# A change to a kernel

A Trainium2 kernel in raw Bass. Each change is traced through the code before it is run; then its result is given, and at the end why.

## The inputs

From the reference program:

~~~python
D_MODEL = 1024
BATCH = 1
SEQ = 256
DEPTH = 2
DEC_BATCH = 1
DEC_SEQ = 32
PAST_LEN = 256
CHUNK = 64
N_AB_LAYERS = (DEPTH + 1) // 2
N_RET_LAYERS = DEPTH // 2
EPS = 1e-6
GLA_HEADS = 4
GLA_DK = 64
GLA_DV = 128
GLA_QK = GLA_HEADS * GLA_DK
A_WIDTH = GLA_HEADS * GLA_DV
GLA_GATE_RANK = 16
GLA_TAU = 16.0
A_COLS = 2 * GLA_QK + A_WIDTH + GLA_GATE_RANK + A_WIDTH
A_SPLITS = [GLA_QK, 2 * GLA_QK, 2 * GLA_QK + A_WIDTH, 2 * GLA_QK + A_WIDTH + GLA_GATE_RANK]
RWKV_HEADS = 8
RWKV_N = 64
B_WIDTH = RWKV_HEADS * RWKV_N
RWKV_DECAY_LORA = 64
RWKV_A_LORA = 64
RWKV_GATE_LORA = 128
RWKV_GN_EPS = 64e-5
B_COLS = 3 * B_WIDTH + RWKV_DECAY_LORA + RWKV_A_LORA + RWKV_GATE_LORA
B_SPLITS = [B_WIDTH, 2 * B_WIDTH, 3 * B_WIDTH, 3 * B_WIDTH + RWKV_DECAY_LORA,
            3 * B_WIDTH + RWKV_DECAY_LORA + RWKV_A_LORA]
RET_HEADS = 4
RET_DK = D_MODEL // RET_HEADS
RET_DV = 2 * D_MODEL // RET_HEADS
RET_QK = RET_HEADS * RET_DK
RET_V = RET_HEADS * RET_DV
D_FF = 2816
~~~

The reference program's inputs, by name, type and shape:

~~~text
x_prompt: float32 [1, 256, 1024]
x_sample: float32 [1, 32, 1024]
state_gla: float32 [1, 1, 4, 64, 128]
state_rwkv: float32 [1, 1, 8, 64, 64]
state_shift: float32 [1, 1, 1, 1792]
state_ret: float32 [1, 1, 4, 256, 512]
norm_mix: float32 [2, 1024]
norm_ffn: float32 [2, 1024]
norm_final: float32 [1024]
ab_w_in: float32 [1, 1024, 3344]
ab_w_out: float32 [1, 1024, 1024]
gla_w_gate2: float32 [1, 16, 256]
gla_b_gate: float32 [1, 256]
gla_norm: float32 [1, 128]
rwkv_mu: float32 [1, 1792]
rwkv_w0: float32 [1, 512]
rwkv_w2: float32 [1, 64, 512]
rwkv_a0: float32 [1, 512]
rwkv_a2: float32 [1, 64, 512]
rwkv_g2: float32 [1, 128, 512]
rwkv_k_k: float32 [1, 512]
rwkv_k_a: float32 [1, 512]
rwkv_r_k: float32 [1, 8, 64]
rwkv_gn_g: float32 [1, 512]
rwkv_gn_b: float32 [1, 512]
ret_w_in: float32 [1, 1024, 6144]
ret_gn_g: float32 [1, 2048]
ret_gn_b: float32 [1, 2048]
ret_w_out: float32 [1, 2048, 1024]
ffn_w1: float32 [1, 1024, 2816]
ffn_w3: float32 [1, 1024, 2816]
ffn_w2: float32 [1, 2816, 1024]
moe_router: float32 [1, 1024, 8]
moe_w1: float32 [1, 8, 1024, 2816]
moe_w3: float32 [1, 8, 1024, 2816]
moe_w2: float32 [1, 8, 2816, 1024]
~~~

## The kernel

This version passes the check below. Parts that the changes do not touch are left out, as marked.

~~~python
from contextlib import ExitStack
import numpy as np
import concourse.bass as bass
from concourse import mybir
from concourse.alu_op_type import AluOpType as ALU
ACT = mybir.ActivationFunctionType
F32 = mybir.dt.float32
I32 = mybir.dt.int32
AX_X = mybir.AxisListType.X
P = 128
D, KD = 1024, 8
TP, TS = 256, 32
# ... lines 13 to 15 left out
GROUPS = [(0, 128), (128, 128), (256, 32)]
DFF = 2816
KF = DFF // P
NEXP = 8
QA, KA, VA, GA, OGA = 0, 256, 512, 1024, 1040
B0 = 1552
RB, KB, VB, LORA = B0, B0 + 512, B0 + 1024, B0 + 1536
RING = 3
RINGX = 6
# ... lines 25 to 31 stand in the diff
    at, n = {}, 0
    for name, w in (("ident", 128), ("ones", 128), ("heads", 128), ("incl_t", 256), ("strict_incl_t", 256),
                    ("strict", 128), ("scan", T), ("chunk", 4), ("ident64", 64), ("cos", T), ("sin", T),
                    ("ret_mask", 4 * 256), ("ret_k", 3 * 4), ("ret_q", 4 * 32), ("cols", 128), ("before", 128)):
# ... lines 36 to 70 left out
    put("cols", np.tile(np.arange(P)[None], (P, 1)))
# ... lines 72 to 84 left out
class Tally:
    def __init__(self, sem, name=""):
        self.sem, self.name, self.base, self.k, self.i, self.per = sem, name, 0, 0, None, 0
    def enter(self, i, per):
        self.base, self.k, self.i, self.per = self.base + self.k, 0, i, per
# ... lines 90 to 97 left out
    def made(self, ins, n=1):
        ins.then_inc(self.sem, n)
        self.k += n
        return ins
    def wait(self, eng, d=0):
        eng.wait_ge(self.sem, self.value(d))
    def next(self, eng, n=1):
        self.k += n
        eng.wait_ge(self.sem, self.value())
    def link(self, eng, ins):
# ... lines 108 to 114 stand in the diff
    rw_plain rw_state_put rw_tok rw_bkx rw_scores rw_scored rw_q rw_squared rw_power rw_grown rw_grow rw_evac
    rw_akv rw_x rw_gh rw_ghs rw_bonus rw_mn rw_z rw_yi rw_mns rw_state rw_step rw_zs rw_ys rw_final rw_y
    rw_mean rw_root shifts_turned mixed abo_added ffn_silu ffn_made ffn_added ret_osb ret_mean ret_osq ret_var
    ret_evac ret_root ret_vturned ret_rotated ret_kturned ret_scores ret_vtok ret_ktok ret_states ret_att
    ret_state_in ret_o ret_stated_p ret_stated_s reto_added ret_done logits frames_turned picked placed
# ... lines 120 to 126 stand in the diff
RW_PER = dict(unit_used=3, rw_evac=3, rw_ksq=1, rw_ksum=1, rw_state_in=1, rw_state_turned=1, rw_feats=1, rw_turned=3,
              rw_plain=1, rw_state_put=1, rw_tok=3, rw_bkx=3, rw_scores=3, rw_scored=3, rw_q=1, rw_squared=12, rw_power=12,
              rw_grow=12, rw_grown=12, rw_akv=1, rw_x=1, rw_gh=1, rw_ghs=1, rw_mn=3, rw_z=1, rw_yi=1, rw_mns=3, rw_step=8,
              rw_state=9, rw_zs=1, rw_ys=1, rw_final=1, rw_y=1, rw_mean=1, rw_ysq=1, rw_var=1, rw_bonus=1, rw_kroot=1,
              rw_yis=1, rw_out=1, rw_centred=1, rw_root=1, dve_chain=17)
FFN_PER = dict(unit_used=6, first_block=6, ffn_made=6, ffn_silu=6)
DOWN_PER = dict(unit_used=3)
# ... lines 134 to 140 stand in the diff
def program(nc, a, o):
    with ExitStack() as ctx:
        layer0 = ExitStack()
        def sb(name, shape, where=ctx, dt=F32):
            return where.enter_context(nc.sbuf_tensor(name, shape, dt))
        ps = ctx.enter_context(nc.psum_tensor("ps", [P, 8, 512], F32))
        sem = {}
        for name in SEMAPHORES.split():
            sem[name] = ctx.enter_context(nc.semaphore(name))
        x_arrived = [ctx.enter_context(nc.semaphore(f"expert_weights_arrived_{s}")) for s in range(RINGX)]
        arrived = [ctx.enter_context(nc.semaphore(f"weights_arrived_{s}")) for s in range(RING)]
        ring = sb("ring", [P, RING, KD * 256])
        const = sb("const", [P, const_layout()[1]])
        rows = sb("rows", [P, 2, P])
# ... lines 155 to 161 left out
        def K(name, lo=0, n=None):
            at, w = const_layout()[0][name]
            return const[:, at + lo:at + (w if n is None else lo + n)]
# ... lines 165 to 231 left out
        R = ExitStack()
# ... lines 233 to 247 left out
        X = ExitStack()
        xring = sb("xring", [P, RINGX, 3 * D], X)
        htok = sb("htok", [P, 3, D], X)
        top = sb("top", [P, 3, 8], X)
        topi = sb("topi", [P, 3, 8], X, mybir.dt.uint32)
        topf = sb("topf", [P, 3, 8], X)
        prob = sb("prob", [P, 3, NEXP], X)
        pick = sb("pick", [P, 3, NEXP + 1], X)
        gate = sb("gate", [P, 3, NEXP], X)
        place = sb("place", [P, 3, NEXP + 1], X)
        small = sb("small", [P, 16], X)
        counts = sb("counts", [P, NEXP], X)
        rounds = sb("rounds", [1, 2], X, I32)
# ... lines 261 to 272 stand in the diff
        final_row = hT[0:1, :, :].rearrange("p k t -> p (k t)")[:, 0:D]
        final_w = yT[:, :, :].rearrange("p k t -> p (k t)")[:, 0:D]
        giveT = hT[0:CAP, KD - 1, :]
        yq = yT[0:TILES, :, :].rearrange("p k t -> p (k t)")[:, D:D + 512]
        FINAL_BANKS = (4, 1, 6)
# ... lines 278 to 285 stand in the diff
        X1, X3, X2 = (a[n][0].rearrange("e (k p) n -> e p k n", p=P) for n in ("moe_w1", "moe_w3", "moe_w2"))
        def norm_columns(r):
            return [V("norm_mix", 0, 8), V("norm_ffn", 0, 8), V("norm_mix", 8, 8), V("norm_ffn", 8, 8)][r]
        def count_rounds(eng):
            return eng.value_load(rounds[0:1, 0:1], min_val=1, max_val=MAX_ROUNDS)
        block = ctx.enter_context(nc.Block())
        @block.sync
        def _(sp):
            used = Tally(sem["unit_used"], "unit_used")
            unit = [0, None, 0]
            def load(parts):
                sent, i, per = unit
                if sent >= RING or i is not None:
                    need = max(sent - RING + 1, 1)
                    sp.wait_ge(sem["unit_used"], need if i is None else i * per + need)
                slot = sent % RING
                for n, (dst, src) in enumerate(parts):
                    sp.dma_start(dst(slot), src).then_inc(arrived[slot], 16)
# ... lines 304 to 306 left out
            sp.dma_start(const[:, 0:256], a["const"][:, 0:256]).then_inc(sem["in_ones"], 16)
            for g in range(2):
                sp.dma_start(xrow[:, g, :], a["x_prompt"][0, g * P:(g + 1) * P, :]).then_inc(sem["in_x"], 16)
            sp.dma_start(xrow[0:TS, 2, :], a["x_sample"][0]).then_inc(sem["in_x"], 16)
            for n, (name, _w) in enumerate(ROWS):
# ... lines 312 to 317 left out
                sp.dma_start(rows[at % P:at % P + w, at // P, :], src.rearrange("(j p) -> j p", p=P)).then_inc(sem["in_rows"], 16)
# ... lines 319 to 368 left out
            sp.wait_ge(sem["slot_free"], RINGX)
            sp.wait_ge(sem["ret_stored"], 32 * 4)
            def half_weights(e, turn, h, parts):
                for q in parts:
                    slot = q % RINGX
                    if (h, q) != (0, 8):
                        sp.wait_ge(sem["slot_free"], turn * TAKEN + (12 * h + q + (2 if (h, q) == (0, 7) else 1)))
                    if q < 8:
                        dst = xring[:, slot, 0:2 * HALF * P].rearrange("p (k n) -> p k n", k=2)
                        src = (X3 if q >= 4 else X1)[bass.ds(e, 1), :, q % 4 * 2:q % 4 * 2 + 2, HALF * P * h:HALF * P * (h + 1)][0]
                    else:
                        k0 = 3 * (q - 8)
                        n = min(3, HALF - k0)
                        dst = xring[:, slot, 0:n * D].rearrange("p (k n) -> p k n", k=n)
# ... lines 383 to 389 stand in the diff
                half_weights(e, turn, 0, range(6, 12))
                half_weights(e, turn, 1, range(12))
                half_weights(sp.snap((turn + 1) % NEXP), turn + 1, 0, range(6))
            half_weights(NEXP - 1, last, 0, range(6, 12))
            half_weights(NEXP - 1, last, 1, range(12))
        @block.tensor
        def _(pe):
            t = {n: Tally(s, n) for n, s in sem.items()}
            unit = [0, None, 0]
            def take():
                k, i, per = unit
                v = 16 * (k // RING + 1)
                pe.wait_ge(arrived[k % RING], v if i is None else i * (16 * per // RING) + v)
                unit[0] += 1
                return k % RING
# ... lines 405 to 411 left out
            def enter(i, per, units):
                for n, p in per.items():
                    t[n].enter(i, p)
                unit[1:] = [i, units]
# ... lines 416 to 424 left out
                    ins = nc.tensor.matmul(ps[:, 7, 0:T], K("ones"), yT[:, k, :], start=k == 0, stop=k == KD - 1)
                t["square_sums"].made(ins)
            pe.wait_ge(sem["in_ones"], 16)
            pe.wait_ge(sem["in_x"], 48)
            for k in range(KD):
                if k >= 4:
                    pe.wait_ge(sem["x_copied"], k - 3)
                for g, (g0, n) in enumerate(GROUPS):
                    ins = nc.tensor.transpose(ps[:, 2 + k % 4, g0:g0 + n], xrow[0:n, g, k * P:(k + 1) * P], K("ident")[0:n, 0:n])
                t["x_turned"].made(ins)
            pe.wait_ge(sem["in_rows"], 16 * len(ROWS))
            nc.tensor.transpose(ps[:, 0, 0:91], rows[0:91, 0, :], K("ident")[0:91, 0:91])
# ... lines 437 to 460 left out
            t["lora_out"].wait(pe)
# ... lines 462 to 464 left out
            with pe.Fori(0, 2) as i:
                enter(i, GLA_PER, 6)
                for b in range(4):
                    if b >= 2:
                        t["gla_evac"].wait(pe, b - 1)
# ... lines 470 to 477 left out
                t["gla_evac"].wait(pe)
                for g, (g0, n) in enumerate(GROUPS):
                    for j, src in enumerate((gf[:, 3, g0:g0 + n], gx[:, 2, g0:g0 + n], gx[:, 3, g0:g0 + n])):
                        ins = nc.tensor.transpose(ps[0:n, 4 + g, j * P:(j + 1) * P], src, K("ident"))
# ... lines 482 to 505 left out
                nc.tensor.matmul(ps[:, 3, 0:T], K("ones"), go[:, 0, :], start=True, stop=True)
# ... lines 507 to 533 left out
                        ins = nc.tensor.transpose(ps[0:n, 5 + g, j * P:(j + 1) * P], src[:, g0:g0 + n], K("ident"))
# ... lines 535 to 649 left out
                    ins = nc.tensor.transpose(ps[:, 2 + s2, 0:P], rst[:, slot, :], K("ident"))
# ... lines 651 to 728 left out
                    ins = nc.tensor.matmul(ps[:, 7, 0:T], K("ones"), ro[:, j, :], start=j == 0, stop=j == 3)
# ... lines 730 to 733 left out
                    ins = nc.tensor.matmul(ps[:, 6, 0:T], K("ones"), rosq[:, j, :], start=j == 0, stop=j == 3)
                t["ret_var"].made(ins)
            def head(first):
                for b in range(12):
                    if b >= 2:
                        t["ret_evac"].wait(pe, b - 1)
# ... lines 740 to 746 left out
                    if b == 8:
                        t["ret_evac"].wait(pe, 8)
# ... lines 749 to 752 left out
                                ins = nc.tensor.transpose(ps[0:n, 4 + g, j * P:(j + 1) * P], rvf[:, j, g0:g0 + n], K("ident"))
# ... lines 754 to 757 left out
                                ins = nc.tensor.transpose(ps[0:n, 2 + g // 2, (2 * (g % 2) + j) * P:(2 * (g % 2) + j + 1) * P], rrot[:, 2 + j, g0:g0 + n], K("ident"))
# ... lines 759 to 792 left out
            for half in range(2):
                for kh in range(2):
                    for j in (2 * half, 2 * half + 1):
# ... lines 796 to 804 left out
                        if j == 1 and kh == 0:
                            ret_var()
                            t["ret_done"].wait(pe, 1)
            pe.wait_ge(sem["reto_added"], 8)
            norm()
            for g, (g0, n) in enumerate(GROUPS):
                for k in range(KD):
                    if g == 0:
                        t["normed"].next(pe)
                    ins = nc.tensor.matmul(ps[0:n, 0, 8 * g:8 * g + 8], hT[:, k, g0:g0 + n], w_router[:, k, :], start=k == 0, stop=k == KD - 1)
                if g == 0:
                    t["slot_free"].made(ins, RINGX)
            t["logits"].made(ins)
            for g, (g0, n) in enumerate(GROUPS):
                for k in range(KD):
                    ins = nc.tensor.transpose(ps[0:n, 1 + 2 * g + k // 4, (k % 4) * P:(k % 4 + 1) * P], hT[:, k, g0:g0 + n], K("ident"))
            t["frames_turned"].made(ins)
# ... lines 822 to 829 stand in the diff
            t["frames_tok"].next(pe)
            for g, (g0, n) in enumerate(GROUPS):
                for k in range(KD):
                    ins = nc.tensor.transpose(ps[0:n, 1 + 2 * g + k // 4, (k % 4) * P:(k % 4 + 1) * P], xT[:, k, g0:g0 + n], K("ident"))
            t["x_turned"].made(ins)
            pe.wait_ge(sem["final_dmas"], 16)
            pe.wait_ge(sem["x_copied"], KD + 1)
# ... lines 837 to 863 stand in the diff
                        for c in range(nb):
                            for x in range(2):
                                k = q % 4 * 2 + x
# ... lines 867 to 875 stand in the diff
                for k in range(0, HALF, 2):
                    pair = range(k, min(k + 2, HALF))
                    if k in (0, 4, 8):
# ... lines 879 to 919 stand in the diff
                    ins = nc.tensor.matmul(ps[0:n, FINAL_BANKS[g] + c, :], giveT[:, g0:g0 + n], yx[:, 512 * c:512 * c + 512], start=True, stop=True)
                t["x_out"].made(ins)
        @block.scalar
        def _(act):
            t = {n: Tally(s, n) for n, s in sem.items()}
            A = nc.scalar.activation
            def enter(i, per):
                for n, p in per.items():
                    t[n].enter(i, p)
# ... lines 929 to 951 left out
            act.wait_ge(sem["x_copied"], KD)
# ... lines 953 to 990 left out
            with act.Fori(0, 2) as i:
# ... lines 992 to 1005 left out
                t["gla_evac"].wait(act)
# ... lines 1007 to 1133 left out
            act.wait_ge(sem["ret_stored"], 32 * 4)
# ... lines 1135 to 1140 left out
            for g, (g0, n) in enumerate(GROUPS):
                ins = A(htok[0:n, g, :], ps[0:n, 1 + 2 * g:3 + 2 * g, :].rearrange("p a n -> p (a n)"), ACT.Copy)
            t["frames_tok"].made(ins)
            t["x_turned"].next(act)
            for g, (g0, n) in enumerate(GROUPS):
                ins = A(xtok[0:n, g, :], ps[0:n, 1 + 2 * g:3 + 2 * g, :].rearrange("p a n -> p (a n)"), ACT.Copy)
                if g < 2:
                    ins.then_inc(sem["x_silu"], 1 + g)
# ... lines 1149 to 1186 stand in the diff
                act.dma_start(o[0][0, g0:g0 + n, :] if g < 2 else o[1][0], htok[0:n, g, :]).then_inc(sem["final_dmas"], 16)
            act.wait_ge(sem["final_dmas"], 16 * 4)
            act.wait_ge(sem["y_stored"], 16 * NEXP)
        @block.vector
        def _(dve):
            t = {n: Tally(s, n) for n, s in sem.items()}
            v = nc.vector
            def enter(i, per):
                for n, p in per.items():
                    t[n].enter(i, p)
# ... lines 1197 to 1199 left out
            def link(ins):
                t["dve_chain"].link(dve, ins)
            def tt(out, x, y, op=ALU.mult):
                return v.tensor_tensor(out, x, y, op)
            def stt(out, x, s, y, op0, op1):
                return v.scalar_tensor_tensor(out=out, in0=x, scalar=s, in1=y, op0=op0, op1=op1)
# ... lines 1206 to 1237 left out
            t["gate_out"].wait(dve)
# ... lines 1239 to 1343 left out
            def rw_masks(p):
# ... lines 1345 to 1353 left out
                t["rw_scored"].wait(dve)
# ... lines 1355 to 1360 left out
            def rw_finish(p):
                t["rw_root"].next(dve)
                t["rw_centred"].wait(dve)
# ... lines 1364 to 1369 left out
            def pair(p, more):
                t["rw_q"].wait(dve)
                for level in range(1, 5):
# ... lines 1373 to 1376 left out
                    t["rw_grown"].wait(dve)
# ... lines 1378 to 1395 left out
                t["rw_mns"].wait(dve)
# ... lines 1397 to 1429 left out
            for b in range(8):
                t["unit_used" if b % 2 else "first_block"].k += 1
                dve.wait_ge(sem["first_block"], 2 + b // 2)
                if b % 2:
                    dve.wait_ge(sem["unit_used"], 1 + 12 + 12 + b // 2 + 1)
# ... lines 1435 to 1460 left out
            def ret_norm(h):
# ... lines 1462 to 1466 left out
                t["ret_centred"].wait(dve)
# ... lines 1468 to 1515 left out
            for half in range(2):
                t["unit_used"].next(dve, 2)
                for b in range(4 * half, 4 * half + 4):
                    if b % 2 == 0:
                        t["unit_used"].next(dve, 1)
                    t["reto_added"].made(tt(xT[:, b, :], ps[:, b % 4, 0:T], xT[:, b, :], ALU.add))
# ... lines 1522 to 1531 stand in the diff
            for g, (g0, n) in enumerate(GROUPS):
                ins = v.tensor_scalar(prob[0:n, g, :], ps[0:n, 0, 8 * g:8 * g + 8], small[0:n, g:g + 1], None, ALU.subtract)
            t["logits_centred"].made(ins)
            t["logits_exp"].next(dve)
            for g, (g0, n) in enumerate(GROUPS):
                ins = v.tensor_reduce(small[0:n, 3 + g:4 + g], prob[0:n, g, :], AX_X, ALU.add)
# ... lines 1538 to 1554 left out
                v.tensor_scalar(pick[0:n, g, 0:NEXP], K("cols", 0, 8)[0:n], topf[0:n, g, 0:1], None, ALU.is_equal)
                ins = v.tensor_scalar(gate[0:n, g, :], K("cols", 0, 8)[0:n], topf[0:n, g, 1:2], None, ALU.is_equal)
            link(ins)
            for g, (g0, n) in enumerate(GROUPS):
                ins = tt(pick[0:n, g, 0:NEXP], pick[0:n, g, 0:NEXP], gate[0:n, g, :], ALU.add)
                tt(small[0:n, 9 + g:10 + g], top[0:n, g, 0:1], top[0:n, g, 1:2], ALU.add)
            t["picked"].made(v.memset(epsb[:, 4:5], 0.0))
            t["picked"].wait(dve)
            for g, (g0, n) in enumerate(GROUPS):
                ins = v.reciprocal(small[0:n, 12 + g:13 + g], small[0:n, 9 + g:10 + g])
            link(ins)
# ... lines 1566 to 1644 stand in the diff
            pool.wait_ge(sem["gla_states"], 2)
            pool.wait_ge(sem["rw_out"], 4)
            pool.wait_ge(sem["shifts_out"], 1)
            for s2, (og, orw, osh) in enumerate(((o[2], o[3], o[4]), (o[6], o[7], o[8]))):
                pool.dma_start(og[0, 0].rearrange("(q h) k v -> (h k) q v", q=2), gla_out[:, :, s2, :]).then_inc(sem["stored"], 16)
                pool.dma_start(orw[0, 0].rearrange("(q h) v k -> (h v) q k", q=4), rw_out[:, :, s2, :]).then_inc(sem["stored"], 16)
                pool.dma_start(osh[0, 0].rearrange("a (j p) -> (a j) p", p=P), shifto[14 * s2:14 * s2 + 14, :]).then_inc(sem["stored"], 16)
            pool.wait_ge(sem["abo_added"], 1)
            nc.gpsimd.memset(yx[:, :], 0.0).then_inc(sem["y_summed"], 1)
# ... lines 1654 to 1659 stand in the diff
            pool.sem_inc(sem["ret_buffer"], 1)
            def store(i):
                for s2, dst in enumerate((o[5], o[9])):
                    pool.dma_start(dst[0, 0, bass.ds(i, 1)][0].rearrange("(x k) v -> k x v", x=2), rS[:, s2, :, :]).then_inc(sem["ret_stored"], 16)
            with pool.Fori(0, 3) as i:
# ... lines 1665 to 1668 left out
                pool.dma_start(rS0[:, :, :], a["state_ret"][0, 0, bass.ds(i + 1, 1)][0].rearrange("(x k) v -> k x v", x=2)).then_inc(sem["ret_state_in"], 16)
                pool.wait_ge(sem["ret_stored"], i * 32 + 32)
                pool.sem_inc(sem["ret_buffer"], 1)
            pool.wait_ge(sem["ret_stated_p"], 4)
# ... lines 1673 to 1679 stand in the diff
            pool.sem_inc(sem["y_summed"], 1)
            pool.wait_ge(sem["y_summed"], 2)
# ... lines 1682 to 1688 stand in the diff
            pool.wait_ge(sem["y_summed"], 8)
            for g, (g0, n) in enumerate(GROUPS):
                nc.gpsimd.tensor_tensor(ygat[0:n, g, 0, :], ygat[0:n, g, 0, :], ygat[0:n, g, 1, :], ALU.add).then_inc(sem["y_summed"], 1)
            pool.wait_ge(sem["y_summed"], 11)
            for g, (g0, n) in enumerate(GROUPS):
                nc.gpsimd.tensor_tensor(xtok[0:n, g, :], xtok[0:n, g, :], ygat[0:n, g, 0, :], ALU.add).then_inc(sem["y_summed"], 1)
_OUTS = [(1, TP, D), (1, TS, D), (1, 1, 4, 64, 128), (1, 1, 8, 64, 64), (1, 1, 1, 1792), (1, 1, 4, 256, 512),
# ... lines 1696 to 1711 left out
~~~

## The check

Each version is built for the chip and then run in the instruction-level simulator with its race detector on. The run must end, and the outputs must be finite and agree with the reference within bounds. A version can fail by a data race, a semaphore race, a deadlock, NaN or inf, wrong values, a read of memory that it has not written, or a refusal by the build. The simulator fills memory that was never written with NaN and refuses most reads of bytes that still belong to an earlier tile.

## Change 1, to the kernel above

~~~diff
--- before.py
+++ after.py
@@ -25,7 +25,7 @@
 CAP = 88
 TILES = 96
 MAX_ROUNDS = -(-T // CAP)
-ZEROED = 16 * (6 + 1 + NEXP * MAX_ROUNDS)
+ZEROED = 16 * (6 + 2 * (1 + NEXP * MAX_ROUNDS))
 EPS = 1e-6
 SMALL_LOADS = 8
 def const_layout():
@@ -108,7 +108,7 @@
         self.made(ins)
         eng.wait_ge(self.sem, self.value())
 SEMAPHORES = """
-    unit_used in_ones in_x in_rows slot_free ret_stored rounds_known normed squares square_sums x_copied
+    unit_used in_ones in_x in_rows slot_free ret_stored routes_known normed squares square_sums x_copied
     x_turned vec_turned first_block in_lora ga_block gate_in gate_blocks lora_in gate_out lora_out lora_mixed
     gla_evac gla_feats gla_scores gla_turned gla_vt gla_kx gla_updates gla_masked gla_states gla_o gla_osq
     gla_osum gla_read rw_ksq rw_ksum rw_ysq rw_var rw_out rw_state_in rw_state_turned rw_feats rw_turned
@@ -120,7 +120,7 @@
     frames_tok final_dmas final_weights x_taken x_out x_give x_h x_read x_y y_stored y_summed x_ready roots in_const
     eps_set lora_raw lora_shifted act_chain gate_log gate_sums gate_exps decay_sums decay_exps gla_root gla_og
     rw_kroot rw_yis rw_centred shifts_out ret_centred ret_buffer logits_centred logits_exp x_silu final_squares
-    final_out dve_chain places_moved stored x_shift
+    final_out dve_chain places_moved stored x_shift x_up x_kept x_rows y_begun
 """
 GLA_PER = dict(unit_used=6, gla_evac=6, gla_feats=1, gla_scores=1, gla_turned=3, gla_vt=3, gla_kx=3, gla_updates=3,
                gla_masked=1, gla_states=1, gla_o=1, gla_osq=1, gla_osum=1, gla_read=1, gla_og=1, gla_root=1, dve_chain=12)
@@ -134,7 +134,7 @@
 RET_PER = dict(unit_used=6, first_block=6, ret_done=1, ret_evac=12, ret_vturned=1, ret_rotated=1, ret_kturned=1, ret_scores=1,
                ret_vtok=1, ret_ktok=1, ret_att=1, ret_state_in=16, ret_o=1, ret_states=1, ret_stated_p=1, ret_stated_s=1, ret_osb=1, ret_mean=1,
                ret_osq=1, ret_var=1, ret_centred=1, ret_root=1, ret_buffer=1, dve_chain=5)
-X_PER = dict(x_give=1, x_taken=2, x_h=2, x_y=1, x_shift=1)
+GATHERED = 2
 HALF = KF // 2
 UNITS = [(0, 4), (4, 5), (9, 2)]
 TAKEN = 24
@@ -261,12 +261,13 @@
         take_f = sb("take_f", [P, 3, CAP], X)
         give_f = sb("give_f", [P, 3, CAP], X)
         hx = sb("hx", [P, KD, CAP], X)
+        hx_next = sb("hx_next", [P, NEXP - 1, KD, CAP], X)
         gx_ = sb("gx_", [P, HALF, TILES], X)
         xsil = sb("xsil", [P, 3, 5 * CAP], X)
         yx = sb("yx", [CAP, D], X)
         xtok = sb("xtok", [P, 3, D], X)
         seat = sb("seat", [P, 3, 2, NEXP], X)
-        line = sb("line", [P, 3, 4], X)
+        line = sb("line", [P, 3, 2, 4], X)
         row = sb("row", [P, 3, 2], X, I32)
         share = sb("share", [P, 3, 2], X)
         X.close()
@@ -278,8 +279,10 @@
         LENT = (6, 7, 3)
         UP_AT = (((0, 0), (1, 0), (2, 0)), ((4, 0), (5, 0), (2, 256)))
         ygat = ring[:, :, :].rearrange("p g (j n) -> p g j n", j=2)
+        xt = ring[:, :, :].rearrange("p g (j n) -> p (g j) n", j=2)
         y_rows = nc.dram_tensor("y_rows", ((1 + NEXP * MAX_ROUNDS) * CAP, D), F32, kind="Internal").ap()
-        Y_ROWS = y_rows.rearrange("(b s) n -> b s n", s=CAP)
+        x_rows = nc.dram_tensor("x_rows", ((1 + NEXP * MAX_ROUNDS) * CAP, D), F32, kind="Internal").ap()
+        Y_ROWS, X_ROWS = (x.rearrange("(b s) n -> b s n", s=CAP) for x in (y_rows, x_rows))
         W_IN = a["ab_w_in"][0].rearrange("(k p) n -> p k n", p=P)
         W_OUT = a["ab_w_out"][0].rearrange("(k p) n -> p k n", p=P)
         W1, W3, W2, W_RET, W_RETO = (a[n][0].rearrange("(k p) n -> p k n", p=P) for n in ("ffn_w1", "ffn_w3", "ffn_w2", "ret_w_in", "ret_w_out"))
@@ -383,7 +386,7 @@
                         src = X2[bass.ds(e, 1), :, HALF * h + k0:HALF * h + k0 + n, :][0]
                     sp.dma_start(dst, src).then_inc(x_arrived[slot], 16)
             half_weights(0, 0, 0, range(6))
-            sp.wait_ge(sem["rounds_known"], 1)
+            sp.wait_ge(sem["routes_known"], 2)
             last = sp.value_load(rounds[0:1, 1:2], min_val=NEXP - 1, max_val=MAX_ROUNDS * NEXP - 1)
             with sp.Fori(0, last) as turn:
                 e = sp.snap(turn % NEXP)
@@ -822,8 +825,8 @@
             t["picked"].next(pe)
             for g, (g0, n) in enumerate(GROUPS):
                 for g2 in range(g):
-                    nc.tensor.matmul(ps[0:n, 7, 8 * g:8 * g + 8], K("ones", 0, n), pick[:, g2, 0:NEXP], start=g2 == 0, stop=False)
-                nc.tensor.matmul(ps[0:n, 7, 8 * g:8 * g + 8], K("before", 0, n)[0:n], pick[0:n, g, 0:NEXP], start=g == 0, stop=True)
+                    nc.tensor.matmul(ps[:, 7, 8 * g:8 * g + 8], K("ones"), pick[:, g2, 0:NEXP], start=g2 == 0, stop=False)
+                nc.tensor.matmul(ps[:, 7, 8 * g:8 * g + 8], K("before", 0, P)[0:n], pick[0:n, g, 0:NEXP], start=g == 0, stop=True)
             for g, (g0, n) in enumerate(GROUPS):
                 ins = nc.tensor.matmul(ps[:, 7, 32:40], K("ones")[0:n], pick[0:n, g, 0:NEXP], start=g == 0, stop=g == 2)
             t["placed"].made(ins)
@@ -837,27 +840,27 @@
             for c in range(2):
                 ins = nc.tensor.matmul(ps[:, 1 + c, :], K("ones")[0:1], final_row[:, 512 * c:512 * c + 512], start=True, stop=True)
             t["final_weights"].made(ins)
-            pe.wait_ge(sem["rounds_known"], 1)
+            pe.wait_ge(sem["routes_known"], 2)
             pe.wait_ge(sem["x_copied"], KD + 2)
-            def gather():
+            def gather(r, e):
                 for k in range(KD):
                     for g in range(3):
-                        ins = nc.tensor.matmul(ps[:, k // 4, (k % 4) * CAP:(k % 4 + 1) * CAP], htok[:, g, k * P:(k + 1) * P], take_f[:, g, :], start=g == 0, stop=g == 2)
+                        ins = nc.tensor.matmul(ps[:, 2 * e + k // 4, (k % 4) * CAP:(k % 4 + 1) * CAP], htok[:, g, k * P:(k + 1) * P], take_f[:, g, :], start=g == 0, stop=g == 2)
                     if k % 4 == 3:
-                        t["x_taken"].made(ins)
-            def x_wait(turn, h, q):
-                pe.wait_ge(x_arrived[q % RINGX], turn * 64 + h * 32 + 16 * (q // RINGX + 1))
-            def half_up(turn, h):
-                half = turn * 2 + h
+                        ins.then_inc(sem["x_taken"], 1)
+            def turn_rows(e):
+                for k in range(KD):
+                    ins = nc.tensor.transpose(ps[:, 2 * (e % 4) + k // 4, (k % 4) * CAP:(k % 4 + 1) * CAP], xt[0:CAP, e - GATHERED, k * P:(k + 1) * P], K("ident", 0, CAP)[0:CAP])
+                    if k % 4 == 3:
+                        ins.then_inc(sem["x_taken"], 1)
+            def x_wait(half, q):
+                pe.wait_ge(x_arrived[q % RINGX], half * 32 + 16 * (q // RINGX + 1))
+            def half_up(half):
                 pe.wait_ge(sem["x_read"], half * 3 + 3)
                 for q in range(8):
-                    if q == 0:
-                        pe.wait_ge(sem["x_h"], turn * 2 + 1)
-                    x_wait(turn, h, q)
+                    x_wait(half, q)
                     w = xring[:, q % RINGX, 0:2 * HALF * P].rearrange("p (k n) -> p k n", k=2)
                     for u, (b0, nb) in enumerate(UNITS):
-                        if q == 0 and u == 1:
-                            pe.wait_ge(sem["x_h"], turn * 2 + 2)
                         if q == 4 and u == 2:
                             pe.wait_ge(sem["x_silu"], half * 3 + 6)
                         bank, c0 = UP_AT[q // 4][u]
@@ -867,9 +870,11 @@
                                 for m in (0, 64):
                                     ins = nc.tensor.matmul(ps[m:m + 64, bank, c0 + c * CAP:c0 + (c + 1) * CAP], w[:, x, (b0 + c) * P + m:(b0 + c) * P + m + 64], hx[:, k, :],
                                                            start=k + c == 0, stop=k == KD - 1, skip_group_check=True)
+                        if q == 7 and u < 2:
+                            ins.then_inc(sem["x_up"], 1)
                     ins.then_inc(sem["slot_free"], 1)
-            def half_down(turn, h):
-                half = turn * 2 + h
+            def half_down(half):
+                pe.wait_ge(sem["x_y"], half + 1)
                 def rows(k):
                     q = 8 + k // 3
                     return xring[:, q % RINGX, k % 3 * D:k % 3 * D + D]
@@ -879,41 +884,44 @@
                         pe.wait_ge(sem["x_read"], half * 3 + (4 + k // 4))
                     for r in pair:
                         if r % 3 == 0:
-                            x_wait(turn, h, 8 + r // 3)
+                            x_wait(half, 8 + r // 3)
                     if len(pair) == 2:
                         for g, (x, c) in enumerate(((0, 0), (0, 1), (1, 1))):
                             for m in range(0, TILES, 32):
-                                ins = nc.tensor.matmul(ps[m:m + 32, 6 + c, :], gx_[:, k + x, m:m + 32], rows(k + x)[:, 512 * c:512 * c + 512], start=False, stop=k == 8, skip_group_check=True)
-                            ins = nc.tensor.matmul(ps[TILES:P, LENT[g], :], gx_[:, k + 1, 32 * g:32 * g + 32], rows(k + 1)[:, 0:512], start=False, stop=k == 8, skip_group_check=True)
+                                ins = nc.tensor.matmul(ps[m:m + 32, 6 + c, :], gx_[:, k + x, m:m + 32], rows(k + x)[:, 512 * c:512 * c + 512], start=k == 0 and x == 0, stop=k == 8 and x == 1 and c == 1, skip_group_check=True)
+                            ins = nc.tensor.matmul(ps[TILES:P, LENT[g], :], gx_[:, k + 1, 32 * g:32 * g + 32], rows(k + 1)[:, 0:512], start=k == 0, stop=k == 8, skip_group_check=True)
                     else:
                         for c in range(2):
                             for m in range(0, TILES, 32):
                                 ins = nc.tensor.matmul(ps[m:m + 32, 6 + c, :], gx_[:, k, m:m + 32], rows(k)[:, 512 * c:512 * c + 512], start=False, stop=True, skip_group_check=True)
                     if any(r % 3 == 2 or r == HALF - 1 for r in pair):
                         ins.then_inc(sem["slot_free"], 1)
-            t["x_give"].next(pe)
-            gather()
             n_rounds = count_rounds(pe)
             with pe.Fori(0, n_rounds) as r:
-                with nc.Fori(0, NEXP, engines=[mybir.EngineType.PE], hint_back_edge=True) as e:
-                    turn = r * NEXP + e
-                    enter(turn, X_PER, 0)
-                    t["x_y"].next(pe)
-                    for bank in LENT:
-                        nc.tensor.matmul(ps[:, bank, 0:1], K("ident"), K("before", 0, 1), start=True, stop=True, skip_group_check=True)
-                    with nc.Fori(0, 2, engines=[mybir.EngineType.PE], hint_back_edge=True) as h:
-                        half_up(turn, h)
-                        half_down(turn, h)
-                    t["x_give"].next(pe)
-                    gather()
-            for name in X_PER:
-                t[name].k = 0
-            enter(n_rounds * NEXP, X_PER, 33)
-            t["x_h"].next(pe, 2)
+                pe.wait_ge(sem["x_y"], r * 16 + 1)
+                pe.wait_ge(sem["x_read"], r * 48 + 3)
+                for e in range(GATHERED):
+                    pe.wait_ge(sem["x_give"], r * GATHERED + (e + 1))
+                    gather(r, e)
+                for e in range(GATHERED, NEXP):
+                    if e == GATHERED:
+                        pe.wait_ge(sem["x_rows"], r * (16 * (NEXP - GATHERED)) + 16 * (NEXP - GATHERED))
+                    if e >= 4:
+                        pe.wait_ge(sem["x_h"], r * (3 * NEXP) + (e - 3))
+                        pe.wait_ge(sem["x_kept"], r * NEXP + (e - 3))
+                    turn_rows(e)
+                with nc.Fori(0, 2 * NEXP, engines=[mybir.EngineType.PE], hint_back_edge=True) as h:
+                    half = pe.snap(r * (2 * NEXP) + h)
+                    pe.wait_ge(sem["x_h"], r * (3 * NEXP) + h + NEXP)
+                    pe.wait_ge(sem["x_kept"], r * NEXP + NEXP)
+                    half_up(half)
+                    half_down(half)
+            pe.wait_ge(sem["x_silu"], n_rounds * 48 + 2)
+            pe.wait_ge(sem["x_read"], n_rounds * 48 + 3)
             for g, (g0, n) in enumerate(GROUPS):
                 ins = nc.tensor.matmul(ps[0:CAP, 0, g0:g0 + n], give_f[:, g, :], K("ident", 0, n), start=True, stop=True)
             t["x_turned"].made(ins)
-            t["x_y"].next(pe)
+            pe.wait_ge(sem["x_y"], n_rounds * 16 + 1)
             pe.wait_ge(sem["x_copied"], KD + 3)
             for g, (g0, n) in enumerate(GROUPS):
                 for c in range(2):
@@ -1149,38 +1157,43 @@
             t["x_copied"].made(ins)
             t["final_weights"].next(act)
             t["x_copied"].made(A(final_w, ps[:, 1:3, :].rearrange("p a n -> p (a n)"), ACT.Copy))
-            act.wait_ge(sem["rounds_known"], 1)
-            def keep_frames():
-                for x in range(2):
-                    t["x_taken"].next(act)
-                    t["x_h"].made(A(hx[:, 4 * x:4 * x + 4, :], ps[:, x, 0:4 * CAP].rearrange("p (k n) -> p k n", k=4), ACT.Copy))
-            keep_frames()
+            act.wait_ge(sem["routes_known"], 2)
+            act.wait_ge(sem["stored"], ZEROED + 16 * 6)
             with act.Fori(0, count_rounds(act)) as r:
+                for e in range(GATHERED, NEXP):
+                    act.dma_start(xt[0:CAP, e - GATHERED, :], X_ROWS[bass.ds(r * NEXP + (e + 1), 1)][0]).then_inc(sem["x_rows"], 16)
+                for e in range(NEXP):
+                    act.wait_ge(sem["x_taken"], r * 16 + (2 * e + 2))
+                    A((hx_next[:, e - 1] if e else hx)[:, 4:8, :], ps[:, 2 * (e % 4) + 1, 0:4 * CAP].rearrange("p (k n) -> p k n", k=4), ACT.Copy).then_inc(sem["x_h"], 1)
                 with act.Fori(0, NEXP) as e:
                     turn = r * NEXP + e
-                    enter(turn, X_PER)
-                    t["x_y"].next(act)
+                    act.wait_ge(sem["x_y"], turn * 2 + 1)
                     act.dma_start(Y_ROWS[bass.ds(turn, 1)][0], yx[:, :]).then_inc(sem["y_stored"], 16)
                     for h in range(2):
                         act.wait_ge(sem["slot_free"], turn * TAKEN + (RINGX + 12 * h + 4))
                         act.wait_ge(sem["x_read"], turn * 6 + (3 * h + 3))
                         for u, (c0, nb) in enumerate(UNITS):
                             A(xsil[:, u, 0:nb * CAP], ps[:, UP_AT[0][u][0], 0:nb * CAP], ACT.Silu).then_inc(sem["x_silu"], 1)
-                    act.wait_ge(sem["y_stored"], turn * 16 + 16)
-                    act.wait_ge(sem["stored"], ZEROED)
-                    act.wait_ge(sem["slot_free"], turn * TAKEN + (RINGX + TAKEN))
-                    A(yx[:, 512:D], ps[0:CAP, 7, :], ACT.Copy)
-                    for g in range(3):
-                        ins = A(yq[32 * g:32 * g + 32, :], ps[TILES:P, LENT[g], :], ACT.Copy)
-                    t["x_shift"].made(ins)
-                    keep_frames()
+                        if h == 0:
+                            act.sem_inc(sem["x_h"], 1)
+                            act.wait_ge(sem["y_stored"], turn * 16 + 16)
+                        else:
+                            act.wait_ge(sem["slot_free"], turn * TAKEN + (RINGX + 12 * h + 8))
+                            A(hx[:, :, :], hx_next[:, bass.ds(e % (NEXP - 1), 1)][:, 0], ACT.Copy).then_inc(sem["x_h"], 1)
+                        act.wait_ge(sem["slot_free"], turn * TAKEN + (RINGX + 12 * h + 12))
+                        if h == 0:
+                            A(yx[:, 512:D], ps[0:CAP, 7, :], ACT.Copy)
+                        else:
+                            act.wait_ge(sem["x_y"], turn * 2 + 2)
+                        for g in range(3):
+                            ins = A(yq[32 * g:32 * g + 32, :], ps[TILES:P, LENT[g], :], ACT.Copy)
+                        ins.then_inc(sem["x_shift"], 1)
             t["x_turned"].next(act)
             t["x_copied"].made(A(giveT[:, :], ps[0:CAP, 0, 0:T], ACT.Copy))
             for g, (g0, n) in enumerate(GROUPS):
                 t["x_ready"].next(act)
                 t["final_squares"].made(A(xtok[0:n, g, :], htok[0:n, g, :], ACT.Square, accum_out=small[0:n, g:g + 1]))
-            for g, (g0, n) in enumerate(GROUPS):
-                t["final_squares"].wait(act, g - 2)
+                t["final_squares"].wait(act)
                 t["roots"].made(A(small[0:n, 3 + g:4 + g], small[0:n, g:g + 1], ACT.Sqrt, bias=eps(EPS)[0:n], scale=1.0 / D))
             for g, (g0, n) in enumerate(GROUPS):
                 t["final_out"].next(act)
@@ -1522,10 +1535,12 @@
             t["x_ready"].made(v.memset(epsb[:, 4:5], 0.0))
             dve.wait_ge(sem["ret_stored"], 32 * 4)
             norm(3)
-            t["logits"].next(dve)
             v.memset(htok[:, 2, :], 0.0)
             v.memset(take_f[:, 2, :], 0.0)
             v.memset(give_f[:, 2, :], 0.0)
+            v.memset(topf[:, 2, :], 0.0)
+            v.memset(gx_[:, :, CAP:TILES], 0.0).then_inc(sem["x_read"], 3)
+            t["logits"].next(dve)
             for g, (g0, n) in enumerate(GROUPS):
                 ins = v.tensor_reduce(small[0:n, g:g + 1], ps[0:n, 0, 8 * g:8 * g + 8], AX_X, ALU.max)
             link(ins)
@@ -1566,79 +1581,82 @@
             for g, (g0, n) in enumerate(GROUPS):
                 ins = stt(gate[0:n, g, :], prob[0:n, g, :], small[0:n, 12 + g:13 + g], pick[0:n, g, 0:NEXP], ALU.mult, ALU.mult)
             link(ins)
+            tt(seat[:, :, :, :], K("cols", 0, NEXP).unsqueeze(1).unsqueeze(1).to_broadcast([P, 3, 2, NEXP]), topf[:, :, 0:2].unsqueeze(3).to_broadcast([P, 3, 2, NEXP]), ALU.is_equal)
+            link(v.tensor_scalar(line[:, :, :, 2], topf[:, :, 0:2], float(CAP), float(CAP), ALU.mult, ALU.add))
             t["placed"].next(dve)
+            link(tt(seat[:, :, :, :], seat[:, :, :, :], ps[:, 7, 0:24].rearrange("p (g e) -> p g e", g=3).unsqueeze(2).to_broadcast([P, 3, 2, NEXP])))
+            link(v.tensor_reduce(line[:, :, :, 0], seat[:, :, :, :], AX_X, ALU.add))
+            link(v.tensor_scalar(line[:, :, :, 1], line[:, :, :, 0], CAP - 0.5, None, ALU.is_gt))
+            for x in range(2, MAX_ROUNDS):
+                link(stt(line[:, :, :, 1], line[:, :, :, 0], x * CAP - 0.5, line[:, :, :, 1], ALU.is_gt, ALU.add))
+            tt(line[:, :, :, 2], line[:, :, :, 2], line[:, :, :, 0], ALU.add)
+            link(v.tensor_scalar(line[:, :, :, 3], line[:, :, :, 1], 7.0 * CAP, None, ALU.mult))
+            t["routes_known"].made(tt(row[:, :, :], line[:, :, :, 2], line[:, :, :, 3], ALU.add))
             for g, (g0, n) in enumerate(GROUPS):
                 v.tensor_copy(place[0:n, g, 0:NEXP], ps[0:n, 7, 8 * g:8 * g + 8])
-                v.tensor_scalar(place[0:n, g, NEXP:NEXP + 1], ps[0:n, 7, 8 * g:8 * g + 1], float(CAP), None, ALU.subtract)
-                v.tensor_copy(pick[0:n, g, NEXP:NEXP + 1], pick[0:n, g, 0:1])
             link(v.tensor_reduce(small[:, 0:1], ps[:, 7, 32:40], AX_X, ALU.max))
             link(v.tensor_scalar(small[:, 1:2], small[:, 0:1], float(CAP), 1.0, ALU.is_gt, ALU.add))
             for x in range(2, MAX_ROUNDS):
                 link(stt(small[:, x:x + 1], small[:, 0:1], float(x * CAP), small[:, x - 1:x], ALU.is_gt, ALU.add))
             link(v.tensor_scalar(small[:, MAX_ROUNDS:MAX_ROUNDS + 1], small[:, MAX_ROUNDS - 1:MAX_ROUNDS], float(NEXP), -1.0, ALU.mult, ALU.add))
-            t["rounds_known"].made(v.tensor_copy(rounds[0:1, 0:2], small[0:1, MAX_ROUNDS - 1:MAX_ROUNDS + 1]))
-            t["rounds_known"].wait(dve)
-            def take(e):
-                for g, (g0, n) in enumerate(GROUPS):
-                    ins = v.tensor_scalar(take_f[0:n, g, :], K("cols", 0, CAP)[0:n], place[0:n, g, bass.ds(e, 1)], pick[0:n, g, bass.ds(e, 1)], ALU.is_equal, ALU.mult)
-                return ins
-            t["x_give"].made(take(0))
-            t["x_taken"].k += 2
+            t["routes_known"].made(v.tensor_copy(rounds[0:1, 0:2], small[0:1, MAX_ROUNDS - 1:MAX_ROUNDS + 1]))
+            t["routes_known"].wait(dve)
             for g, (g0, n) in enumerate(GROUPS):
                 for j in range(2):
                     v.tensor_scalar(share[0:n, g, j:j + 1], top[0:n, g, j:j + 1], small[0:n, 12 + g:13 + g], None, ALU.mult)
-                    ins = stt(seat[0:n, g, j, :], K("cols", 0, NEXP)[0:n], topf[0:n, g, j:j + 1], place[0:n, g, 0:NEXP], ALU.is_equal, ALU.mult)
-            link(ins)
-            for g, (g0, n) in enumerate(GROUPS):
-                ins = v.tensor_reduce(line[0:n, g, 0:2], seat[0:n, g, :, :], AX_X, ALU.add)
-            link(ins)
-            for g, (g0, n) in enumerate(GROUPS):
-                ins = stt(line[0:n, g, 2:4], topf[0:n, g, 0:2], float(CAP), line[0:n, g, 0:2], ALU.mult, ALU.add)
-                for x in range(1, MAX_ROUNDS):
-                    ins = v.tensor_scalar(seat[0:n, g, :, x], line[0:n, g, 0:2], x * CAP - 0.5, 7.0 * CAP, ALU.is_gt, ALU.mult)
-            link(ins)
-            for x in range(1, MAX_ROUNDS):
-                for g, (g0, n) in enumerate(GROUPS):
-                    ins = tt(line[0:n, g, 2:4], line[0:n, g, 2:4], seat[0:n, g, :, x], ALU.add)
-                link(ins)
-            for g, (g0, n) in enumerate(GROUPS):
-                ins = v.tensor_scalar(row[0:n, g, :], line[0:n, g, 2:4], float(CAP), None, ALU.add)
-            v.memset(gx_[:, :, CAP:TILES], 0.0).then_inc(sem["x_read"], 3)
             t["x_y"].made(v.memset(yx[:, :], 0.0))
             n_rounds = count_rounds(dve)
             with dve.Fori(0, n_rounds) as r:
+                for e in range(NEXP):
+                    if e < GATHERED:
+                        if e:
+                            dve.wait_ge(sem["x_taken"], r * 16 + 2 * e)
+                        for g, (g0, n) in enumerate(GROUPS):
+                            ins = v.tensor_scalar(take_f[0:n, g, :], K("cols", 0, CAP)[0:n], place[0:n, g, e:e + 1], pick[0:n, g, e:e + 1], ALU.is_equal, ALU.mult)
+                        ins.then_inc(sem["x_give"], 1)
+                    dve.wait_ge(sem["x_taken"], r * 16 + (2 * e + 1))
+                    v.tensor_copy((hx_next[:, e - 1] if e else hx)[:, 0:4, :], ps[:, 2 * (e % 4), 0:4 * CAP].rearrange("p (k n) -> p k n", k=4)).then_inc(sem["x_kept"], 1)
                 with dve.Fori(0, NEXP) as e:
                     turn = r * NEXP + e
-                    enter(turn, X_PER)
-                    t["x_taken"].wait(dve)
                     for g, (g0, n) in enumerate(GROUPS):
                         v.tensor_scalar(give_f[0:n, g, :], K("cols", 0, CAP)[0:n], place[0:n, g, bass.ds(e, 1)], gate[0:n, g, bass.ds(e, 1)], ALU.is_equal, ALU.mult)
-                    t["x_give"].made(take(e + 1))
                     for h in range(2):
-                        dve.wait_ge(sem["slot_free"], turn * TAKEN + (RINGX + 12 * h + 8))
                         for u, (c0, nb) in enumerate(UNITS):
-                            dve.wait_ge(sem["x_silu"], turn * 6 + (3 * h + u + 4))
+                            if u < 2:
+                                dve.wait_ge(sem["x_up"], turn * 4 + (2 * h + u + 1))
+                            else:
+                                dve.wait_ge(sem["slot_free"], turn * TAKEN + (RINGX + 12 * h + 8))
+                            dve.wait_ge(sem["x_silu"], turn * 6 + (3 * h + u + 3))
                             bank, at = UP_AT[1][u]
                             tt(gx_[:, c0:c0 + nb, 0:CAP], xsil[:, u, 0:nb * CAP].rearrange("p (c n) -> p c n", c=nb),
                                ps[:, bank, at:at + nb * CAP].rearrange("p (c n) -> p c n", c=nb)).then_inc(sem["x_read"], 1)
-                    t["x_shift"].next(dve)
-                    dve.wait_ge(sem["y_stored"], turn * 16 + 16)
-                    t["x_y"].made(tt(yx[:, 0:512], ps[0:CAP, 6, :], yq[0:CAP, :], ALU.add))
-                for g, (g0, n) in enumerate(GROUPS):
-                    ins = v.tensor_scalar(place[0:n, g, :], place[0:n, g, :], float(CAP), None, ALU.subtract)
+                        if h == 0:
+                            dve.wait_ge(sem["y_stored"], turn * 16 + 16)
+                            dve.wait_ge(sem["x_shift"], turn * 2 + 1)
+                            tt(yx[:, 0:512], ps[0:CAP, 6, :], yq[0:CAP, :], ALU.add).then_inc(sem["x_y"], 1)
+                        else:
+                            dve.wait_ge(sem["slot_free"], turn * TAKEN + (RINGX + TAKEN))
+                            tt(yx[:, 0:512], ps[0:CAP, 6, :], yx[:, 0:512], ALU.add).then_inc(sem["y_begun"], 1)
+                            tt(yx[:, 512:D], ps[0:CAP, 7, :], yx[:, 512:D], ALU.add)
+                            dve.wait_ge(sem["x_shift"], turn * 2 + 2)
+                            dve.wait_ge(sem["y_begun"], turn + 1)
+                            tt(yx[:, 0:512], yx[:, 0:512], yq[0:CAP, :], ALU.add).then_inc(sem["x_y"], 1)
+                for g, (g0, n) in enumerate(GROUPS):
+                    ins = v.tensor_scalar(place[0:n, g, 0:NEXP], place[0:n, g, 0:NEXP], float(CAP), None, ALU.subtract)
                 ins.then_inc(sem["places_moved"], 1)
                 dve.wait_ge(sem["places_moved"], r + 1)
-            for name in X_PER:
-                t[name].k = 0
-            enter(n_rounds * NEXP, X_PER)
             dve.wait_ge(sem["y_summed"], 14)
-            for g, (g0, n) in enumerate(GROUPS):
-                t["x_out"].next(dve)
-                t["x_ready"].made(tt(htok[0:n, g, :], ps[0:n, FINAL_BANKS[g]:FINAL_BANKS[g] + 2, :].rearrange("p a n -> p (a n)"), xtok[0:n, g, :], ALU.add))
-            for g, (g0, n) in enumerate(GROUPS):
+            def finish(g, g0, n):
                 t["roots"].next(dve)
                 link(v.reciprocal(small[0:n, 6 + g:7 + g], small[0:n, 3 + g:4 + g]))
                 t["final_out"].made(stt(htok[0:n, g, :], htok[0:n, g, :], small[0:n, 6 + g:7 + g], final_w[0:n], ALU.mult, ALU.mult))
+            for g, (g0, n) in enumerate(GROUPS):
+                t["x_out"].next(dve)
+                t["x_ready"].made(tt(htok[0:n, g, :], ps[0:n, FINAL_BANKS[g]:FINAL_BANKS[g] + 2, :].rearrange("p a n -> p (a n)"), xtok[0:n, g, :], ALU.add))
+                if g == 1:
+                    finish(0, *GROUPS[0])
+            finish(1, *GROUPS[1])
+            finish(2, *GROUPS[2])
         @block.gpsimd
         def _(pool):
             pool.wait_ge(sem["gla_read"], 2)
@@ -1654,6 +1672,7 @@
             pool.wait_ge(sem["y_summed"], 1)
             with pool.Fori(0, 1 + NEXP * MAX_ROUNDS) as i:
                 pool.dma_start(Y_ROWS[bass.ds(i, 1)][0], yx[:, :]).then_inc(sem["stored"], 16)
+                pool.dma_start(X_ROWS[bass.ds(i, 1)][0], yx[:, :]).then_inc(sem["stored"], 16)
             pool.wait_ge(sem["stored"], ZEROED)
             pool.wait_ge(sem["normed"], 3 * KD)
             pool.dma_start(rS0[:, :, :], a["state_ret"][0, 0, 0].rearrange("(x k) v -> k x v", x=2)).then_inc(sem["ret_state_in"], 16)
@@ -1673,7 +1692,12 @@
             pool.wait_ge(sem["ret_stated_s"], 4)
             store(3)
             pool.wait_ge(sem["ret_stored"], 32 * 4)
-            pool.wait_ge(sem["rounds_known"], 1)
+            pool.wait_ge(sem["frames_tok"], 1)
+            pool.wait_ge(sem["routes_known"], 1)
+            for j in range(2):
+                for g, (g0, n) in enumerate(GROUPS):
+                    pool.indirect_dma_start(x_rows[:, :], bass.IndirectOffsetOnAxis(ap=row[0:n, g, j:j + 1], axis=0), htok[0:n, g, :], None).then_inc(sem["stored"], 16)
+            pool.wait_ge(sem["routes_known"], 2)
             pool.wait_ge(sem["x_y"], 1)
             n_rounds = count_rounds(pool)
             pool.wait_ge(sem["y_stored"], n_rounds * (16 * NEXP))
@@ -1682,7 +1706,7 @@
             for j in range(2):
                 for g, (g0, n) in enumerate(GROUPS):
                     pool.indirect_dma_start(ygat[0:n, g, j, :], None, y_rows[:, :], bass.IndirectOffsetOnAxis(ap=row[0:n, g, j:j + 1], axis=0)).then_inc(sem["stored"], 16)
-            pool.wait_ge(sem["stored"], ZEROED + 16 * 6)
+            pool.wait_ge(sem["stored"], ZEROED + 16 * 12)
             for j in range(2):
                 for g, (g0, n) in enumerate(GROUPS):
                     nc.gpsimd.tensor_scalar(ygat[0:n, g, j, :], ygat[0:n, g, j, :], share[0:n, g, j:j + 1], None, ALU.mult).then_inc(sem["y_summed"], 1)
~~~

### Trace

1. Hunks in order.
 - `ZEROED` now counts two zeroing DMAs per block (33 blocks, MAX_ROUNDS 4).
 - Semaphores: `rounds_known` becomes `routes_known`; `x_up x_kept x_rows y_begun` are new. `X_PER` goes, `GATHERED` is 2.
 - SBUF: `hx_next` [P,7,8,88] is added, `line` is widened, `xt` views `ring`. DRAM: `x_rows`.
 - SP waits for `routes_known` 2.
 - PE: place matmuls write 128 partitions; experts 0-1 are gathered, 2-7 transposed from `xt`; one loop of 16 halves; new start flags in banks 6, 7, 3.
 - ACT: loads `xt`, fills `hx_next`, copies `hx`, evacuates per half.
 - DVE: memsets move earlier; rows are computed first; both halves are summed in `yx`; the tail is interleaved.
 - Pool: zeroes and scatters `x_rows`; the final `stored` target rises.

2. Space. `hx_next` takes 7·8·88·4 = 19712 bytes per partition and `line` grows by 48. Listed X buffers give about 137.7 KB; the known permanent ones give `ring` 24576, `const` about 13.5 KB, `rows` 1024, and xT, hT, yT 9216 each. The sum is near 204.4 KB of about 212,800 bytes. Other permanent buffers are left out, so the total cannot be formed; some risk remains.

3. Moved memsets. `htok`, `take_f`, `give_f`, `topf`, `gx_` are cleared before `t["logits"].next(dve)`. Could they overlay live retention buffers? DVE first passes `ret_stored` 128 and `norm(3)`, which follows PE's last product with `W_RETO`. PE then reads `hT` and `w_router`; where `w_router` lies is left out. ACT's write of `htok[0:32,2]` follows its logits exponent, which needs `logits_centred`, issued after the memsets.

4. Rows. For place = 88r+s and expert e, `line[...,2]` is 88+88e+place and column 3 is 616r. The sum is 88(1+e+8r)+s, the block that ACT reads with `r * NEXP + (e + 1)`. Thresholds 87.5, 175.5, 263.5 cover rounds 1 to 3. Are the group 2 partitions 32-127 written? `topf[:,2,:]` is zeroed, and the place matmul now writes `ps[:, 7, ...]` on all partitions (`before` [32,128] against `pick[0:32]`). Only one operand of the `seat` multiply is in PSUM. Dependent operations are linked.

5. DRAM order. Pool waits `stored` >= ZEROED before the scatter, so zeroing precedes it; it also waits for `frames_tok` and `routes_known` 1. Six scatters add 96, and ACT waits ZEROED+96. Pool's last gathers add another 96, matching ZEROED+192. Each such wait is on a full total, so partial DMA counts cannot meet it early. ACT's new wait also covers the removed `stored` wait before `yx` is rewritten. Zeroing reads `yx` before DVE clears it: DVE's `ret_stored` lies after pool's ZEROED.

6. Filling, r=0. Gathers 0 and 1 use banks 0-3; transposes e=2,3 use 4-7; e=4 returns to banks 0,1 after `x_h` 1 and `x_kept` 1, so both readers have finished. Last, e=7: banks 6,7 after counts 4 and 4. DVE reads the even bank at `x_taken` 2e+1 and ACT the odd at 2e+2, while PE writes another bank. `take_f` for e=1 waits `x_taken` 2; `x_give` is 2 per round. `x_rows` is 96 per round, awaited in full. `xt` has six [88,1024] pieces over the 24576 bytes of `ring`. No wait cycle appears.

7. `x_h`: eight fills and 16 loop increments make 24 per round. Half 0 waits 8, half 1 waits 9 (`act.sem_inc`), half 2 waits 10 (the `hx` copy). Half 15 waits 23. Could the sequencer increment overtake a copy's? PE passed the previous value before producing the slots that ACT awaited, so no. The `hx` copy follows slot count 6+12+8, after all up products of half 1. At e=7 the index 7%7=0 copies stale expert 1, but the next round refills `hx` after `x_y` r·16+1, which follows that copy through `x_shift`. The modulus 7 on a loop register is new; the Trainium skill does not say whether it builds.

8. `x_silu` starts at 1+2=3, yet DVE waits `turn * 6 + (3 * h + u + 3)`: for turn 0, u=0 that is 3, met before any Silu. Is `xsil` read early? DVE also waits `x_up` 1, which PE raises at q=7, after waiting `x_silu` half·3+6 at q=4. All three Silus have completed by then; u=2 waits for slot 8, later still. The ordering holds through PE, so the off-by-one is harmless. DVE reads bank 4 while PE writes 5 or 2: different banks.

9. Down product. At k=0, x=0 start clears banks 6 and 7 in quadrants 0, 1, 2; the lent matmuls clear quadrant 3 of banks 6, 7, 3. The x=1 product for bank 7 accumulates, as does k=10. The Trainium skill on PSUM gives the zero region as bank × written quadrants, so these starts do not erase one another. The removed identity matmuls are thus replaced. Slot increments in a half are 8+4, unchanged, so the SP counts hold.

10. Evacuation, turn 0. PE's half 0 waits `x_y` 1. ACT copies bank 7 and the lent strips, `x_shift` 1; DVE adds bank 6 and `yq`, `x_y` 2; half 1 down waits 2. In half 1 DVE reads banks 6,7 on partitions 0-87 while ACT reads partitions 96-127. Is that a collision? The skill's collision rule is per bank × quadrant, and quadrant 3 is not in DVE's range. ACT rewrites `yq` only after `x_y` 2, and `y_begun` 1 orders DVE's last read of `yx[:,0:512]`. Final `x_y` is 3, needed by turn 1. The store uses `yx` after it, and `y_stored` 16(turn+1) guards rewriting. Last turn: 16n+1, as the tail waits.

11. Tail. PE waits `x_silu` 48n+2, one below the total, but also `x_read` 48n+3, which follows every Silu. Bank 0 is then free. ACT's square, wait, root for group 0 needs only `x_ready` of group 0, so `finish(0)` after group 1 cannot deadlock. `htok` was read by scatter and gather before. Pool's `ring` gather follows all transposes through `y_stored`.

12. Forecast: a pass. The riskiest new access is DVE's `xsil` read under the loosened `x_silu` wait; `pe.wait_ge(sem["x_silu"], half * 3 + 6)` ahead of `x_up` closes it. What remains is space and overlays in left-out lines, including `yx` at a later address, and the modulus in the build.

Verdict before the run: it passes the check (chance of passing: 77 in 100).

### Result

The version passed the check. It also gave the right result on a Trainium2 chip.

## Why change 1 passed

A near version failed with a data race:

~~~text
RaceCondition: Single-core race (core 0)
READ(yx) without proper synchronization with prior op WRITE(yx) which is DVE instruction #763, but this READ is only synchronized with DVE instructions through #762.
Prior Instruction I-6210 : DVE TensorTensor wait:S[slot_free]>=R[DVE_tmp_6207] out=[dt.float32@yx_set:[[1024, 88], [1, 512]]] in=[dt.float32@ps_set+3072:[[4096, 88], [1, 512]], dt.float32@yx_set:[[1024, 88], [1, 512]]] op=AluOpType.add 
Current Instruction I-6215 : DVE TensorTensor wait:S[x_shift]>=R[DVE_tmp_6212] out=[dt.float32@yx_set:[[1024, 88], [1, 512]]] in=[dt.float32@yx_set:[[1024, 88], [1, 512]], dt.float32@yT_set+1024:[[2304, 88], [1, 512]]] op=AluOpType.add  update:S[x_y]++1
~~~

From that version to this one (the hunks that bear on the fault; 6 others are left out):

~~~diff
--- before.py
+++ after.py
@@ -121,5 +121,5 @@
     eps_set lora_raw lora_shifted act_chain gate_log gate_sums gate_exps decay_sums decay_exps gla_root gla_og
     rw_kroot rw_yis rw_centred shifts_out ret_centred ret_buffer logits_centred logits_exp x_silu final_squares
-    final_out dve_chain places_moved stored x_shift x_up x_kept x_rows
+    final_out dve_chain places_moved stored x_shift x_up x_kept x_rows y_begun
 """
 GLA_PER = dict(unit_used=6, gla_evac=6, gla_feats=1, gla_scores=1, gla_turned=3, gla_vt=3, gla_kx=3, gla_updates=3,
@@ -1636,10 +1637,11 @@
                         else:
                             dve.wait_ge(sem["slot_free"], turn * TAKEN + (RINGX + TAKEN))
-                            tt(yx[:, 0:512], ps[0:CAP, 6, :], yx[:, 0:512], ALU.add)
+                            tt(yx[:, 0:512], ps[0:CAP, 6, :], yx[:, 0:512], ALU.add).then_inc(sem["y_begun"], 1)
                             tt(yx[:, 512:D], ps[0:CAP, 7, :], yx[:, 512:D], ALU.add)
                             dve.wait_ge(sem["x_shift"], turn * 2 + 2)
+                            dve.wait_ge(sem["y_begun"], turn + 1)
                             tt(yx[:, 0:512], yx[:, 0:512], yq[0:CAP, :], ALU.add).then_inc(sem["x_y"], 1)
                 for g, (g0, n) in enumerate(GROUPS):
-                    ins = v.tensor_scalar(place[0:n, g, :], place[0:n, g, :], float(CAP), None, ALU.subtract)
+                    ins = v.tensor_scalar(place[0:n, g, 0:NEXP], place[0:n, g, 0:NEXP], float(CAP), None, ALU.subtract)
                 ins.then_inc(sem["places_moved"], 1)
                 dve.wait_ge(sem["places_moved"], r + 1)
~~~

The easiest place to break is half 1 on DVE. `tt(yx[:, 0:512], ps[0:CAP, 6, :], yx[:, 0:512], ALU.add)` writes columns that a later add, `tt(yx[:, 0:512], yx[:, 0:512], yq[0:CAP, :], ALU.add)`, reads on the same engine.

The near version had only the `x_shift` wait between them. That semaphore comes from ACT, whose half-1 strip copies wait for the earlier `x_y` value `turn * 2 + 2`, so it proves nothing about the first add. The message names that pair: I-6210 writes `yx` as DVE instruction #763, and I-6215 reads it while synchronized only through #762, likely the last `gx_` product, covered by PE's `x_read` wait and `slot_free`.

This version adds `.then_inc(sem["y_begun"], 1)` to the first add and `dve.wait_ge(sem["y_begun"], turn + 1)` before the reader. One increment per turn makes the count exact.

The deciding rule is in the message and on the skill's VectorE page: queue order and the DRAIN do not make a same-engine read-after-write safe. That page also says one intervening DVE op removed the staleness it measured, and the add on `yx[:, 512:D]` intervenes here; whether the near version reads stale data on a chip is not run.

The trace in hindsight. The forecast was right. Step 10 decided it: "`y_begun` 1 orders DVE's last read of `yx[:,0:512]`" is the exact pair of the near version's message, although step 12 ranked the `xsil` read as riskier. The recounts agree: 19712 bytes, 33 blocks, 88(1+e+8r)+s, 24 `x_h` per round, 8+4 slots per half, `x_silu` starting at 3, `x_y` ending at 16n+1. Steps 2 and 3 rested partly on left-out lines: the space total, `w_router`'s place and ACT's logits exponent. The pass settles the space doubt and the `e % (NEXP - 1)` index in the build.

To carry over. When a change makes one VectorE instruction read what an earlier VectorE instruction wrote, check for a wait on an increment made by that writer or by a later VectorE compute instruction, or for an explicit drain, between them; a wait on another engine's semaphore counts only if that increment itself depends on the write.
